# A change to a kernel

A Trainium2 kernel in raw Bass. Each change is traced through the code before it is run; then its result is given, and at the end why.

## The inputs

From the reference program:

~~~python
D_MODEL = 1024
BATCH = 1
SEQ = 1024
DEPTH = 1
N_MEM = 256
EPS = 1e-5
NEG_INF = -1e30
H_A = 8
HD_A = 64
D_A = H_A * HD_A
WIN_DIL = ((128, 1), (512, 4), (2048, 16))
BLK = 128
D_B = D_MODEL - D_A
S5_CH = 16
S5_G = D_B // S5_CH
S5_P = 64
D_IN = 3 * D_A + D_B
NUM_BUCKETS = 32
REL_MAX_DIST = 2048
H_X = 4
HD_X = 128
D_X = H_X * HD_X
N_EXPERTS = 32
TOP_K = 4
D_FF = D_MODEL
SWIGLU_ALPHA = 1.702
SWIGLU_LIMIT = 7.0
MOE_BLOCK = 128
kernel_name = "hybrid_dilated_s5_moe_trunk"
_drawn_inputs = setup_inputs
def setup_inputs(seed: int = 0) -> dict:
    key = jax.random.key(seed)
    ks = iter(jax.random.split(key, 40))
    def nrm(shape, scale):
        return scale * jax.random.normal(next(ks), shape, jnp.float32)
    def gain(shape):
        return 1.0 + nrm(shape, 0.01)
    L = DEPTH
    n_idx = jnp.arange(S5_P, dtype=jnp.float32)
    return {
        "x": nrm((BATCH, SEQ, D_MODEL), 1.0),
        "mem": nrm((BATCH, N_MEM, D_MODEL), 1.0),
        "rel_bias": nrm((NUM_BUCKETS, H_A), 0.2),
        "norm_mix": gain((L, D_MODEL)),
        "w_in": nrm((L, D_MODEL, D_IN), D_MODEL ** -0.5),
        "s5_a_re": -0.5 + nrm((L, S5_G, S5_P), 0.01),
        "s5_a_im": math.pi * n_idx + nrm((L, S5_G, S5_P), 0.01),
        "s5_b_re": nrm((L, S5_G, S5_P, S5_CH), (2 * S5_CH) ** -0.5),
        "s5_b_im": nrm((L, S5_G, S5_P, S5_CH), (2 * S5_CH) ** -0.5),
        "s5_c_re": nrm((L, S5_G, S5_CH, S5_P), (2 * S5_P) ** -0.5),
        "s5_c_im": nrm((L, S5_G, S5_CH, S5_P), (2 * S5_P) ** -0.5),
        "s5_log_dt": jax.random.uniform(next(ks), (L, S5_G), jnp.float32,
                                        math.log(1e-3), math.log(1e-1)),
        "s5_d": nrm((L, D_B), 1.0),
        "w_glu": nrm((L, D_B, D_B), D_B ** -0.5),
        "b_glu": nrm((L, D_B), 0.01),
        "g_out_attn": gain((L, D_A)),
        "g_out_ssm": gain((L, D_B)),
        "w_out": nrm((L, D_MODEL, D_MODEL), D_MODEL ** -0.5),
        "norm_xattn": gain((L, D_MODEL)),
        "norm_mem": gain((L, D_MODEL)),
        "w_xq": nrm((L, D_MODEL, D_X), D_MODEL ** -0.5),
        "w_xkv": nrm((L, D_MODEL, 2 * D_X), D_MODEL ** -0.5),
        "w_xo": nrm((L, D_X, D_MODEL), D_X ** -0.5),
        "norm_moe": gain((L, D_MODEL)),
        "w_router": nrm((L, D_MODEL, N_EXPERTS), D_MODEL ** -0.5),
        "b_router": nrm((L, N_EXPERTS), 0.01),
        "w1": nrm((L, N_EXPERTS, D_MODEL, 2 * D_FF), D_MODEL ** -0.5),
        "b1": nrm((L, N_EXPERTS, 2 * D_FF), 0.01),
        "w2": nrm((L, N_EXPERTS, D_FF, D_MODEL), D_FF ** -0.5),
        "b2": nrm((L, N_EXPERTS, D_MODEL), 0.01),
        "norm_final": gain((D_MODEL,)),
    }
def setup_inputs(seed=0):
    import zlib
    import numpy as np
    out = dict(_drawn_inputs(seed))
    spreads = {}
    factors = {'s5_a_re': 64.0,
     'b_glu': 5.786,
     'g_out_attn': 3.736,
     'g_out_ssm': 3.739,
     'norm_xattn': 8.0,
     'norm_mem': 8.0,
     'b1': 64.0,
     'b2': 64.0,
     'norm_final': 30.762,
     'norm_moe': 8.0,
     'b_router': 8.0}
    for name, (base, spread) in spreads.items():
        noise = np.random.default_rng([zlib.crc32(name.encode()), seed]).standard_normal(out[name].shape)
        drawn = base * np.exp(spread * noise) if base else spread * noise
        out[name] = __import__('jax').numpy.asarray(drawn.astype(out[name].dtype))
    for name, factor in factors.items():
        out[name] = (out[name] * factor).astype(out[name].dtype)
    return out
~~~

## The kernel

This version passes the check below. Parts that the changes do not touch are left out, as marked.

~~~python
import math
from collections import namedtuple
from contextlib import ExitStack
import numpy as np
import concourse.bass as bass
from concourse import mybir
F32 = mybir.dt.float32
I32 = mybir.dt.int32
U32 = mybir.dt.uint32
ACT = mybir.ActivationFunctionType
ALU = mybir.AluOpType
AX = mybir.AxisListType
P = 128
E = 32
D = 1024
S = 1024
NB = S // P
KC = D // P
# ... lines 19 to 26 left out
CH = 16
G = D_B // CH
ST = 64
T = 8
J = S // T
N_MEM, H_X, HD_X = 256, 4, 128
TOPK, F = 4, 1024
LIMIT, ALPHA = 7.0, 1.702
# ... lines 35 to 46 stand in the diff
ONEHOT_ROWS = NUM_BUCKETS + 1
def shape_constants():
    r = np.arange(64) - 31
    near = [P * delta - 4 * r - (e - 3) for e in range(7) for delta in (1, 0)]
# ... lines 51 to 65 left out
        self.eng, self.sem, self.n = eng, sem, 0
# ... lines 67 to 72 left out
def memory(nc, ctx):
    m = {}
    def at(name, kib, shape, dt=F32):
        t = nc.alloc_sbuf_tensor_at(name, shape, dt, offset=BASE + int(kib * KB))
        m[name] = t
        return t
# ... lines 79 to 203 left out
    at("gate_l", 51, [P, WIN])
    places = [8 * i if i < 6 else 64 + 8 * (i - 6) for i in range(RING)]
    m["we"] = [at(f"we{i}", kib, [P, KC, WIN]) for i, kib in enumerate(places)]
    at("xT", 130, [P, KC, WIN])
    at("actT", 138, [P, KC, WIN])
    at("act", 146, [P, 2, 512])
# ... lines 210 to 215 stand in the diff
    at("need_any", 55, [1, 1], I32)
    at("held_f", 55.125, [1, E])
    at("mask", 55.25, [P, 2])
    at("gx", 55.28125, [P, 3, 2], I32)
    at("sx", 55.3125, [P, 3, 2], I32)
    at("gs", 55.34375, [P, 3, 2])
# ... lines 222 to 234 left out
    m["ps"] = ctx.enter_context(nc.psum_tensor("ps", [P, 8, 512], F32))
    m["w_in"] = [nc.alloc_semaphore(name=f"we_in{i}") for i in range(RING)]
# ... lines 237 to 239 left out
def root(nc, m, ch, col, width, n=1):
    cols = slice(col, col + n)
# ... lines 242 to 244 left out
def phase_abc(nc, block, m, a, sem):
    x_in = [sem(f"x_in{b}") for b in range(NB)]
    mem_in, par_in, c_in, b_in, gain_in, mix_in, bn_in, oh_in = (
        sem(n) for n in ("mem_in", "par_in", "c_in", "b_in", "gain_in", "mix_in", "bn_in", "oh_in"))
    wa_in = [sem(f"wa_in{i}") for i in range(6)]
    line_out, skewed, u_out, U_in, zero_ok, pad_out, k_out, m1_in = (
        sem(n) for n in ("line_out", "skewed", "u_out", "U_in", "zero_ok", "pad_out", "k_out", "m1_in"))
# ... lines 252 to 256 left out
        sem(n) for n in ("lam_ok", "lam_act", "lam_inv", "s5_step", "prep_ok", "tables_ok", "bt_ok", "cp_step"))
    scan_step, ones_row = sem("scan_step"), sem("ones_row")
    scored, maxed, exped, den_step, divided, probs_t, near_ok, far_t, far_ok, valued, squares, normed = (
        sem(n) for n in ("scored", "maxed", "exped", "den_step", "divided", "probs_t", "near_ok", "far_t", "far_ok", "valued", "squares", "normed"))
# ... lines 261 to 265 left out
    banks, at = [], {}
    def plan(name, who):
        at[name] = len(banks)
        banks.append(who)
    for half in range(2):
# ... lines 271 to 305 left out
    def first(b):
# ... lines 307 to 313 left out
    def _(sp):
        def rows_in(b):
# ... lines 316 to 411 left out
        for half in range(2):
# ... lines 413 to 499 left out
    def _(dve):
# ... lines 501 to 531 left out
        wide = [P, G, CH]
# ... lines 533 to 624 left out
        def divide(t):
            lo = first(tiles[t][1])
            dve.wait_ge(exped, 2 * t + 2)
            cols = slice(2 * (t % 4), 2 * (t % 4) + 2)
# ... lines 629 to 850 left out
    def _(pool):
# ... lines 852 to 928 left out
        for dst, half, part, sign in ((F12[up, 0], up, 0, 1.0), (F12[dn, 0], dn, 1, -1.0), (F12[up, 1], up, 1, -1.0),
                                      (F12[dn, 1], dn, 0, -1.0)):
            ch.link(ts(dst, Pw[half, :, part, :], sign, None, ALU.mult))
        for dst, half, part, sign in ((G12[up, 0], up, 0, 1.0), (G12[dn, 0], dn, 1, 1.0), (G12[up, 1], up, 1, -1.0),
                                      (G12[dn, 1], dn, 0, 1.0)):
            ch.link(ts(dst, Pw[half, 0:T, part, :], sign, None, ALU.mult))
        for part in range(2):
            ch.link(nc.gpsimd.tensor_copy(m.a8[:, part, :], Pw[:, T, 0, :]))
        for dst, half, sign in ((m.a8[up, 2], up, 1.0), (m.a8[dn, 2], dn, -1.0), (m.a8[up, 3], up, -1.0), (m.a8[dn, 3], dn, 1.0)):
            ch.link(ts(dst, Pw[half, T, 1, :], sign, None, ALU.mult))
        pool.sem_inc(tables_ok, 1)
        wide = [P, G, CH]
# ... lines 941 to 976 left out
def phase_d(nc, block, m, a, sem):
# ... lines 978 to 981 left out
        sem(n) for n in ("gelued", "sq_b", "sq_h", "rooted_d", "step_pool", "step_dve", "step_act"))
    summed = sem("summed")
    gated, scaled_b, h_ready, xn_ready, maxed_x, exped_x, px_ready, y_added = (
        sem(n) for n in ("gated", "scaled_b", "h_ready", "xn_ready", "maxed_x", "exped_x", "px_ready", "y_added"))
    groups, at = [], {}
    def plan(name, count, by):
        at[name] = len(groups)
        groups.extend(by if isinstance(by, list) else [by] * count)
    both = ["act", "dve"]
# ... lines 991 to 1025 left out
        half, k = divmod(i, 8)
# ... lines 1027 to 1052 left out
    def _(pe):
        count = [0]
# ... lines 1055 to 1105 left out
        for half in range(2):
# ... lines 1107 to 1147 left out
    def _(dve):
# ... lines 1149 to 1196 left out
        def softmax_front(blk):
            cols = slice(4 * (blk % 2), 4 * (blk % 2) + 4)
# ... lines 1199 to 1204 left out
        def softmax_back(blk):
            cols = slice(4 * (blk % 2), 4 * (blk % 2) + 4)
# ... lines 1207 to 1305 left out
def phase_e(nc, block, m, a, sem):
# ... lines 1307 to 1320 left out
    def _(sp):
        sp.dma_start(a.acc_dram[0:S].rearrange("(b p) d -> p b d", p=P), m.h[:]).then_inc(acc_out, 16)
        sp.dma_start(a.acc_dram[S:S + WIN].rearrange("(b p) d -> p b d", p=P), m.h[:, 0:WIN // P]).then_inc(acc_out, 16)
        for half in range(2):
            if half:
                sp.wait_ge(xn3, 4)
            sp.dma_start(a.xn_dram[512 * half:512 * half + 512].rearrange("(b p) d -> p b d", p=P), (m.xn, m.xnb)[half][:]).then_inc(xn_out, 16)
        sp.wait_ge(acc_out, 32)
        sp.wait_ge(xn_out, 32)
        sp.wait_ge(xn3, 4)
# ... lines 1331 to 1337 stand in the diff
    def _(act):
        act.dma_start(m.wr[:], a.w_router.rearrange("(k p) n -> p k n", p=P)).then_inc(wr_in, 16)
        act.dma_start(m.br[:], a.b_router.rearrange("(n a) -> n a", a=1)).then_inc(wr_in, 16)
        for i in range(0, 16, 2):
            half, k = divmod(i, 8)
# ... lines 1343 to 1347 left out
    def _(pe):
        for half in range(2):
# ... lines 1350 to 1361 left out
        for half in range(2):
# ... lines 1363 to 1375 left out
        nc.tensor.matmul(bank(RK + 1)[:, 0:NB * E], m.ones[:], mask, start=True, stop=True).then_inc(filled, 1)
# ... lines 1377 to 1381 left out
    def _(dve):
# ... lines 1383 to 1391 left out
        for half in range(2):
            dve.wait_ge(filled, LG + half + 1)
            v.tensor_scalar(m.logitT[:, half * 512:(half + 1) * 512], bank(LG + half)[0:E, :], m.br[:], None, ALU.add).then_inc(e_dve, 1)
# ... lines 1395 to 1466 left out
    def _(pool):
# ... lines 1468 to 1471 left out
        g.iota(m.iota_w[:], [[1, WIN]], base=0, channel_multiplier=0, allow_small_or_imprecise_dtypes=True).then_inc(consts, 1)
        g.iota(m.tok1[:], [[P, NB]], base=1, channel_multiplier=1, allow_small_or_imprecise_dtypes=True)
        g.iota(m.rev[:], [[-1, E]], base=E - 1, channel_multiplier=0, allow_small_or_imprecise_dtypes=True).then_inc(consts, 1)
        g.iota(m.at_row[:], [[P, NB]], base=0, channel_multiplier=1, allow_small_or_imprecise_dtypes=True).then_inc(consts, 1)
# ... lines 1476 to 1479 left out
        g.iota(m.dumpid[:], [[0, WIN // 2], [P, 2]], base=DUMP + 1, channel_multiplier=1, allow_small_or_imprecise_dtypes=True).then_inc(consts, 1)
# ... lines 1481 to 1483 left out
def piece_source(a, s, i, e):
    if SLOT_WIDTH[s] > P:
        if i < 8:
            lo = F * (i % 2) + WIN * (i // 2)
            src = a.w1[bass.ds(e, 1), :, lo:lo + WIN]
        else:
            lo = WIN * (i - 8)
            src = a.w2[bass.ds(e, 1), :, lo:lo + WIN]
        return src.rearrange("o (k p) n -> p (o k) n", p=P)
    if i < 8:
        c, part, half = i // 4, i // 2 % 2, i % 2
        src = a.w1[bass.ds(e, 1), 512 * half:512 * half + 512, F * part + 512 * c:F * part + 512 * c + 512]
    else:
        half, n = divmod(i - 8, 2)
# ... lines 1498 to 1521 stand in the diff
        sem(n) for n in ("l2_full", "l2_dve", "o_ready", "idx_ok", "col_ok", "init_f", "need_ok"))
    more = {n: sem("more_" + n) for n in ("idx", "in", "xt", "xc", "w", "row", "l1", "glu", "sig", "act", "at", "ac", "l2", "o", "out", "free", "seen")}
    groups, at = [], {}
    def plan(name, who):
        at[name] = len(groups)
        groups.append(who)
    def plan_x(s):
        for half in range(tiles_of[s]):
# ... lines 1530 to 1545 stand in the diff
        if groups[g] == "out":
            s, i = next(name[1:] for name in at if at[name] == g)
# ... lines 1548 to 1570 stand in the diff
            eng.wait_ge(l2_full, l2_before[s] + (2 * (i - 8) + 2 if wide[s] else i - 7))
    def out_ready(s, half):
# ... lines 1573 to 1603 stand in the diff
                    sp.reg_load(left, m.need[0:1, bass.ds(s * NB + w, 1)])
                    with sp.If(sp.snap(left, min_val=0, max_val=1) > 0):
                        e = sp.snap(reg, min_val=0, max_val=E - 1)
                        n = sp.snap(count, min_val=0, max_val=E * NB)
                        sp.wait_ge(more["free"], n + 1)
                        load_rows(sp, m, a, NARROW, e, more["row"])
                        for i in range(PIECES):
                            sp.dma_start(piece_view(m, NARROW, i), piece_source(a, NARROW, i, e)).then_inc(more["w"], 16)
                        sp.reg_add(count, count, 1)
                    sp.reg_mov(left, 0)
            sp.reg_mov(count, 0)
        sp.reg_mov(flag, 0)
    @block.gpsimd
# ... lines 1617 to 1627 stand in the diff
                    q = out_tile(s - 3, half)
                    pool.wait_ge(scattered[q % 2], 16 * (q // 2 + 1))
# ... lines 1630 to 1635 stand in the diff
            if wide[s]:
                g.tensor_copy(m.b1s[:, c, :], m.b1T[:, bass.ds(e * 16, 16)]).then_inc(col_ok, 1)
                g.tensor_copy(m.b2s[:, c, :], m.b2T[:, bass.ds(e * KC, KC)]).then_inc(col_ok, 1)
        def gather(s):
            for half in range(tiles_of[s]):
                q, rows = tile0[s] + half, P if half == 0 else rest[s]
# ... lines 1642 to 1647 stand in the diff
            for half in range(tiles_of[s]):
                q, rows = out_tile(s, half), P if half == 0 else rest[s]
                pool.wait_ge(o_ready, out_ready(s, half))
                if half == 0 and s:
                    before = out_tile(s - 1, tiles_of[s - 1] - 1)
# ... lines 1653 to 1673 stand in the diff
        pool.reg_load(flag, m.need_any[0:1, 0:1])
        with pool.If(pool.snap(flag, min_val=0, max_val=1) > 0):
            count, left = pool.alloc_register("count_pool"), pool.alloc_register("left_pool")
            pool.reg_mov(count, 0)
            with pool.Fori(0, E) as s:
                with pool.Fori(0, NB) as w:
                    pool.reg_load(left, m.need[0:1, bass.ds(s * NB + w, 1)])
                    with pool.If(pool.snap(left, min_val=0, max_val=1) > 0):
                        n = pool.snap(count, min_val=0, max_val=E * NB)
                        pool.wait_ge(more["idx"], n * 2 + 2)
                        pool.sem_inc(more["seen"], 1)
                        pool.indirect_dma_start(m.xg0[:], None, a.xn_dram, bass.IndirectOffsetOnAxis(m.gx[:, 0, 0:1], 0),
                                                bounds_check=last_token, oob_is_err=False).then_inc(more["in"], 16)
                        pool.wait_ge(more["o"], n * 2 + 2)
                        pool.sem_inc(more["seen"], 1)
                        pool.indirect_dma_start(a.acc_dram, bass.IndirectOffsetOnAxis(m.sx[:, 0, 0:1], 0), m.orow0[:], None,
                                                bounds_check=last_row, oob_is_err=True, compute_op=ALU.add).then_inc(more["out"], 16)
# ... lines 1691 to 1697 left out
    def _(pe):
# ... lines 1699 to 1703 left out
            emit(t_bank(n)).then_inc(t_full, 1)
            group[0] += 1
        def x_in(s):
# ... lines 1707 to 1712 stand in the diff
                            k = 4 * quarter + i
                            last = nc.tensor.transpose(out[:, P * i:P * i + P], xg[q % 2][:, k * P:(k + 1) * P], m.ident[:])
                        return last
                    put(emit)
        def rows_out(s, half):
            if half == 0:
                pe.wait_ge(l2_dve, l2_dve_before[s + 1])
# ... lines 1720 to 1724 left out
                put(emit)
        def x_ready(s):
            for half in range(tiles_of[s]):
# ... lines 1728 to 1755 stand in the diff
                    if c == 1 and part == 0:
# ... lines 1757 to 1779 stand in the diff
            elif s:
                pe.wait_ge(o_ready, o_before[s])
        def act_in(s, c):
            pe.wait_ge(acted, acts_before[s] + c + 1)
# ... lines 1784 to 1788 left out
        def broad(s):
            W = SLOT_WIDTH[s]
            x_ready(s)
            for j in range(JF):
                bank = m.ps[:, j % 4, :]
                if j >= 4:
                    pe.wait_ge(l1_free, free_before[s] + j - 3)
                elif j == 0 and s:
                    pe.wait_ge(l1_free, free_before[s])
                for part in range(2):
                    i = 2 * (j // 2) + part
                    if j % 2 == 0:
                        piece_ready(s, i)
                    view = piece_view(m, s, i)
                    for k in range(KC):
                        last = nc.tensor.matmul(bank[:, part * WIN:part * WIN + W], view[:, k, (j % 2) * P:(j % 2 + 1) * P], m.xT[:, k, 0:W],
                                                start=(k == 0), stop=(k == KC - 1))
# ... lines 1806 to 1812 stand in the diff
                if j % 2 == 0 and ks[0] == 0:
                    piece_ready(s, i)
                view = piece_view(m, s, i)
                for k in ks:
                    last = nc.tensor.matmul(m.ps[:, 4 + j % 2, 0:W], view[:, k, (j % 2) * P:(j % 2 + 1) * P], m.actT[:, k, 0:W],
                                            start=(k == 0), stop=(k == KC - 1))
                if ks[-1] == KC - 1:
                    last.then_inc(l2_full, 1)
            second_free(s)
            pe.wait_ge(acted, acts_before[s] + 3)
            second(0, range(6))
            second(1, range(6))
            pe.wait_ge(acted, acts_before[s] + 4)
            second(0, range(6, KC))
            second(1, range(6, KC))
# ... lines 1828 to 1836 stand in the diff
        pe.reg_load(flag, m.need_any[0:1, 0:1])
        with pe.If(pe.snap(flag, min_val=0, max_val=1) > 0):
            count, left = pe.alloc_register("count_pe"), pe.alloc_register("left_pe")
            pe.reg_mov(count, 0)
            with pe.Fori(0, E) as s:
                with pe.Fori(0, NB) as w:
                    pe.reg_load(left, m.need[0:1, bass.ds(s * NB + w, 1)])
                    with pe.If(pe.snap(left, min_val=0, max_val=1) > 0):
# ... lines 1845 to 1851 left out
                        pe.wait_ge(more["row"], n * 96 + 96)
                        pe.wait_ge(more["w"], n * 16 * PIECES + 16 * PIECES)
# ... lines 1854 to 1857 left out
                        for i in range(8):
                            c, part, half = i // 4, i // 2 % 2, i % 2
# ... lines 1860 to 1877 left out
                        pe.reg_add(count, count, 1)
                    pe.reg_mov(left, 0)
            pe.reg_mov(count, 0)
        pe.reg_mov(flag, 0)
    @block.vector
# ... lines 1883 to 1888 stand in the diff
        v.memset(m.crow[:], 0.0).then_inc(init_f, 1)
        def x_out(s):
            W = SLOT_WIDTH[s]
            for half in range(tiles_of[s]):
                g = at[("X", s, half, 0)]
                dve.wait_ge(t_full, g + 1)
                cols = P if half == 0 else rest[s]
# ... lines 1896 to 1903 left out
        def narrow(s):
            for c in range(2):
                sg, glu, lin = m.sg[:, c, :], m.glu[:, c, :], m.lin[:, c, :]
                if acts_before[s] + c > 1:
                    dve.wait_ge(acted, acts_before[s] + c - 1)
                dve.wait_ge(l1_full, l1_before[s] + 4 * c + 2)
                v.tensor_scalar(glu, m.ps[:, c, :], LIMIT, None, ALU.min).then_inc(glu_ok, 1)
                dve.wait_ge(l1_full, l1_before[s] + 4 * c + 4)
                v.tensor_scalar(lin, m.ps[:, 2 + c, :], LIMIT + 1, 1.0 - LIMIT, ALU.min, ALU.max).then_inc(l1_free, 1)
                dve.wait_ge(swished, acts_before[s] + c + 1)
# ... lines 1914 to 1918 left out
        def broad(s):
            C, col = SLOT_WIDTH[s], s % 3
            dve.wait_ge(col_ok, 2 * wide[:s + 1].count(True))
            def front(j):
                bank, b, i = m.ps[:, j % 4, :], (j // 2) % 2, j % 2
                if i == 0 and acts_before[s] + j // 2 > 1:
                    dve.wait_ge(acted, acts_before[s] + j // 2 - 1)
                dve.wait_ge(l1_full, l1_before[s] + j + 1)
                v.tensor_scalar(m.glu[:, b, i * WIN:i * WIN + C], bank[:, 0:C], m.b1s[:, col, j:j + 1], LIMIT, ALU.add, ALU.min).then_inc(glu_ok, 1)
                v.tensor_scalar(m.lin[:, b, i * WIN:i * WIN + C], bank[:, WIN:WIN + C], m.b1s[:, col, JF + j:JF + j + 1], LIMIT + 1, ALU.add, ALU.min).then_inc(l1_free, 1)
            def pair(t, b):
                return t[:, b, :].rearrange("p (i w) -> p i w", i=2)[:, :, 0:C]
            def back(p):
                b = p % 2
                sg, glu, lin = pair(m.sg, b), pair(m.glu, b), pair(m.lin, b)
                dve.wait_ge(swished, acts_before[s] + p + 1)
                link(v.tensor_tensor(sg, sg, glu, ALU.mult))
                v.scalar_tensor_tensor(out=m.actT[:, 2 * p:2 * p + 2, 0:C], in0=lin, scalar=1.0 - LIMIT, in1=sg, op0=ALU.max, op1=ALU.mult).then_inc(acted, 1)
# ... lines 1937 to 1943 left out
        def second(s, C, col):
            if s and wide[s - 1]:
                dve.wait_ge(t_full, at[("O", s - 1, 3)] + 1)
            for j in range(KC):
                dve.wait_ge(l2_full, l2_before[s] + j + 1)
                v.tensor_scalar(m.outT[:, j, 0:C], m.ps[:, 4 + j % 2, 0:C], m.b2s[:, col, j:j + 1], None, ALU.add).then_inc(l2_dve, 1)
        v.tensor_scalar(lin_bias, lin_bias, 1.0, None, ALU.add).then_inc(init_f, 1)
# ... lines 1951 to 1955 left out
        link(v.tensor_tensor(m.over[:], m.held_f[:].unsqueeze(2).to_broadcast([1, E, NB]), m.lim[:], ALU.is_gt))
        link(v.scalar_tensor_tensor(out=m.lim[:], in0=start, scalar=float(P), in1=width, op0=ALU.add, op1=ALU.is_gt))
        link(v.tensor_tensor(m.over[:], m.over[:], m.lim[:], ALU.mult))
# ... lines 1959 to 1973 stand in the diff
        dve.reg_load(flag, m.need_any[0:1, 0:1])
# ... lines 1975 to 1981 stand in the diff
                dve.reg_load(reg, m.slot_e[0:1, bass.ds(s, 1)])
                with dve.Fori(0, NB) as w:
                    dve.reg_load(left, m.need[0:1, bass.ds(s * NB + w, 1)])
                    with dve.If(dve.snap(left, min_val=0, max_val=1) > 0):
                        n = dve.snap(count, min_val=0, max_val=E * NB)
                        col = dve.snap(reg, min_val=0, max_val=E - 1) * NB + w
                        dve.wait_ge(more["free"], n + 1)
                        held, mv = m.mask[:, 0:1], m.mask[:, 1:2]
                        v.tensor_copy(m.gs[:, 0, 0:1], m.gate_l[:, bass.ds(col, 1)]).then_inc(more["glu"], 1)
                        v.tensor_tensor(held, m.at_row[:, bass.ds(w, 1)], m.widths[:, bass.ds(s, 1)], ALU.is_lt).then_inc(more["glu"], 1)
                        v.tensor_tensor(mv, m.dumpid[:, 0:1], m.idx_s[:, bass.ds(col, 1)], ALU.subtract).then_inc(more["glu"], 1)
# ... lines 1993 to 1996 left out
                        v.tensor_tensor(m.gx[:, 0, 0:1], held, m.idx_g[:, bass.ds(col, 1)], ALU.add).then_inc(more["idx"], 1)
                        v.tensor_tensor(m.sx[:, 0, 0:1], mv, m.idx_s[:, bass.ds(col, 1)], ALU.add).then_inc(more["idx"], 1)
# ... lines 1999 to 2003 left out
                        for c in range(2):
                            v.tensor_scalar(m.glu[:, c, :], m.ps[:, c, :], LIMIT, None, ALU.min).then_inc(more["glu"], 1)
# ... lines 2006 to 2019 left out
    def _(act):
        def x_out(s):
            for half in range(tiles_of[s]):
                g = at[("X", s, half, 1)]
                act.wait_ge(t_full, g + 1)
                cols = P if half == 0 else rest[s]
# ... lines 2026 to 2029 left out
        def rows_out(s, half):
            q, rows = out_tile(s, half), P if half == 0 else rest[s]
            if q >= 2:
                act.wait_ge(scattered[q % 2], 16 * (q // 2))
            act.wait_ge(idx_ok, 3 * s + 3)
            for quarter in range(2):
                g = at[("O", s, 2 * half + quarter)]
                act.wait_ge(t_full, g + 1)
                nc.scalar.activation(orow[q % 2][0:rows, quarter * 512:(quarter + 1) * 512], t_bank(g)[0:rows, :], ACT.Identity,
                                     scale=m.gs[0:rows, s % 3, half:half + 1]).then_inc(o_ready, 1)
        def swish(s, p, C):
            if acts_before[s] + p > 1:
                act.wait_ge(acted, acts_before[s] + p - 1)
            src, dst = m.glu[:, p % 2, :], m.sg[:, p % 2, :]
            if wide[s]:
                act.wait_ge(glu_ok, glu_before[s] + 2 * p + 2)
                src, dst = (t.rearrange("p (i w) -> p i w", i=2)[:, :, 0:C] for t in (src, dst))
            else:
# ... lines 2048 to 2066 stand in the diff
                    swish(s, c, P)
                    if c == 0 and s and wide[s - 1]:
                        rows_out(s - 1, 0)
                        rows_out(s - 1, 1)
# ... lines 2071 to 2077 stand in the diff
                    act.wait_ge(scattered[q % 2], 16 * (q // 2))
                act.wait_ge(idx_ok, 3 * s + 3)
                for n in range(2):
                    act.wait_ge(l2_full, l2_before[s] + n + 3)
                    nc.scalar.activation(orow[q % 2][:, n * 512:(n + 1) * 512], m.ps[:, 4 + n, :], ACT.Identity,
                                         scale=m.gs[:, s % 3, 0:1]).then_inc(o_ready, 1)
# ... lines 2084 to 2086 left out
        with act.If(act.snap(flag, min_val=0, max_val=1) > 0):
            count, left = act.alloc_register("count_act"), act.alloc_register("left_act")
            act.reg_mov(count, 0)
            with act.Fori(0, E) as s:
                with act.Fori(0, NB) as w:
                    act.reg_load(left, m.need[0:1, bass.ds(s * NB + w, 1)])
                    with act.If(act.snap(left, min_val=0, max_val=1) > 0):
# ... lines 2094 to 2097 left out
                        for r in range(2):
                            nc.scalar.activation(m.orow0[:, r * 512:(r + 1) * 512], m.ps[:, 4 + r, :], ACT.Identity,
                                                 scale=m.gs[:, 0, 0:1]).then_inc(more["o"], 1)
# ... lines 2101 to 2104 left out
def phase_g(nc, block, m, a, sem):
# ... lines 2106 to 2108 left out
    def _(sp):
        for b in range(NB):
            sp.dma_start(m.fin[:, b], a.acc_dram[b * P:(b + 1) * P]).then_inc(f_in[b], 16)
# ... lines 2112 to 2139 left out
def hybrid_trunk_kernel(nc, aps):
    aps = dict(aps, **{name: nc.dram_tensor(name, shape, F32).ap() for name, shape in _SCRATCH.items()})
    a = namedtuple("Arrays", aps)(**aps)
    with ExitStack() as ctx:
        ctx.enter_context(nc.allow_non_contiguous_dma(reason="gains and parameters stand by column, a few KB in all"))
        m = memory(nc, ctx)
        for phase in PHASES:
            held = []
            def sem(name):
                held.append(nc.alloc_semaphore(name=name))
                return held[-1]
# ... lines 2151 to 2179 left out
~~~

## The check

Each version is built for the chip and then run in the instruction-level simulator with its race detector on. The run must end, and the outputs must be finite and agree with the reference within bounds. A version can fail by a data race, a semaphore race, a deadlock, NaN or inf, wrong values, a read of memory that it has not written, or a refusal by the build. The simulator fills memory that was never written with NaN and refuses most reads of bytes that still belong to an earlier tile. The race detector takes semaphore waits and drains, with what follows from them, as order. Queue order serves between TensorE's matmuls and transposes, except in the row-tile case below; on another engine it does not order a compute instruction's write after an earlier compute instruction's read, whatever the distance. It also counts as data races, when nothing orders them, two engines on one PSUM bank and 32-partition quadrant, reads included; two matmuls from different row tiles of one tiling mode into one bank and quadrant; and two Pool instructions in which different Q7 cores both read or both write the same 16 partitions, the cores being counted from each operand's start partition. A wait on an engine's compute instruction covers its earlier compute instructions. Most reads of SBUF or PSUM bytes last written under another tensor's name are refused, padding included.

## Change 1, to the kernel above

~~~diff
--- before.py
+++ after.py
@@ -35,12 +35,14 @@
 LINE, FAR_LINE, BIAS = 1280, 896, 448
 WIN = 256
 NWIN = S // WIN
-RANK_WIDTH = (256, 224, 200, 168, 164, 164, 160, 160, 160, 156, 144, 136, 136, 132) + (P,) * 18
-RANK = tuple(r for i in range(14) for r in (i, 31 - i)) + (17, 16, 15, 14)
-SLOT_WIDTH = tuple(RANK_WIDTH[r] for r in RANK)
+RANK_WIDTH = (256, 224, 200, 168, 164, 164, 160, 160, 160, 156, 144, 136, 136, 132) + (P,) * 16 + (64, 64)
+SLOTS = ((0,), (30, 31)) + tuple((r,) for i in range(1, 14) for r in (i, 30 - i)) + ((16,), (15,), (14,))
+SLOT_WIDTH = tuple(RANK_WIDTH[r[0]] if len(r) == 1 else P for r in SLOTS)
+NS = len(SLOTS)
 PIECES, RING = 12, 14
 PRELOADED = PIECES
-NARROW = E - 1
+PIECE0 = tuple(PIECES * sum(len(r) for r in SLOTS[:s]) for s in range(NS + 1))
+NARROW = NS - 1
 DUMP = S
 KB = 1024
 BASE = 16640
@@ -210,6 +212,8 @@
     at("outT", 150, [P, KC, WIN])
     at("orow0", 158, [P, D])
     at("orow1", 162, [P, D])
+    at("high", 168, [P, WIN])
+    at("sel", 169, [P, P])
     at("lim", 52, [1, E, NB])
     at("over", 53, [1, E, NB])
     at("need", 54, [1, E * NB], I32)
@@ -1331,7 +1335,7 @@
         sp.wait_ge(filled, 18)
         sp.wait_ge(sorted_ok, 1)
         first = sp.alloc_register("expert_first")
-        sp.reg_load(first, m.slot_e[0:1, RANK[0]:RANK[0] + 1])
+        sp.reg_load(first, m.slot_e[0:1, SLOTS[0][0]:SLOTS[0][0] + 1])
         for i in range(PRELOADED):
             load_piece(sp, m, a, 0, i, sp.snap(first, min_val=0, max_val=E - 1))
     @block.scalar
@@ -1498,24 +1502,26 @@
         src = a.w2[bass.ds(e, 1), 512 * half:512 * half + 512, 512 * n:512 * n + 512]
     return src.rearrange("o (k p) n -> p (o k) n", p=P)
 def piece_view(m, s, i):
-    tile = m.we[(PIECES * s + i) % RING]
+    tile = m.we[(PIECE0[s] + i) % RING]
     return tile[:] if SLOT_WIDTH[s] > P else tile[:].rearrange("p k n -> p (k n)").rearrange("p (k n) -> p k n", n=512)
 def load_piece(sp, m, a, s, i, e):
-    n = PIECES * s + i
-    return sp.dma_start(piece_view(m, s, i), piece_source(a, s, i, e)).then_inc(m.w_in[n % RING], 16)
-def load_rows(sp, m, a, s, e, sem):
+    n = PIECE0[s] + i
+    return sp.dma_start(piece_view(m, s, i), piece_source(a, s, i // len(SLOTS[s]), e)).then_inc(m.w_in[n % RING], 16)
+def load_rows(sp, m, a, s, e, sem, row=0):
     for r in range(4):
-        sp.dma_start(m.brow[32 * r:32 * r + 1, s % 2, :], a.b1[bass.ds(e, 1), 512 * r:512 * r + 512]).then_inc(sem, 16)
+        sp.dma_start(m.brow[32 * r + row:32 * r + row + 1, s % 2, :], a.b1[bass.ds(e, 1), 512 * r:512 * r + 512]).then_inc(sem, 16)
     for r in range(2):
-        sp.dma_start(m.crow[32 * r:32 * r + 1, s % 2, :], a.b2[bass.ds(e, 1), 512 * r:512 * r + 512]).then_inc(sem, 16)
+        sp.dma_start(m.crow[32 * r + row:32 * r + row + 1, s % 2, :], a.b2[bass.ds(e, 1), 512 * r:512 * r + 512]).then_inc(sem, 16)
 def phase_f(nc, block, m, a, sem):
     wide = [w > P for w in SLOT_WIDTH]
+    paired = [len(r) == 2 for r in SLOTS]
     rest = [w - P for w in SLOT_WIDTH]
     tiles_of = [2 if x else 1 for x in wide]
-    tile0 = [sum(tiles_of[:s]) for s in range(E + 1)]
+    tile0 = [sum(tiles_of[:s]) for s in range(NS + 1)]
     JF = F // P
     row_in = [sem("row_in0"), sem("row_in1")]
     gathered, scattered = [sem("gathered0"), sem("gathered1")], [sem("scattered0"), sem("scattered1")]
+    high_in, low_ok, pair_in, pair_out = sem("high_in"), sem("low_ok"), sem("pair_in"), sem("pair_out")
     rows_done, t_full, t_act, t_dve = (sem(n) for n in ("rows_done", "t_full", "t_act", "t_dve"))
     l1_full, l1_free, glu_ok, swished, acted, step_f = (sem(n) for n in ("l1_full", "l1_free", "glu_ok", "swished", "acted", "step_f"))
     l2_full, l2_dve, o_ready, idx_ok, col_ok, init_f, need_ok = (
@@ -1530,16 +1536,16 @@
             plan(("X", s, half, 0), "dve")
             plan(("X", s, half, 1), "act")
     plan_x(0)
-    for s in range(E):
+    for s in range(NS):
         if s and wide[s - 1]:
             for i in range(4):
                 plan(("O", s - 1, i), "out")
         if not wide[s]:
             plan(("A", s, 0), "act")
             plan(("A", s, 1), "act")
-        if s + 1 < E:
+        if s + 1 < NS:
             plan_x(s + 1)
-    taken = [at[("X", s, half, 1)] + 1 for s in range(E) for half in range(tiles_of[s])]
+    taken = [at[("X", s, half, 1)] + 1 for s in range(NS) for half in range(tiles_of[s])]
     def t_bank(g):
         return m.ps[:, 6 + g % 2, :]
     def t_copied(eng, g):
@@ -1548,23 +1554,25 @@
             eng.wait_ge(o_ready, o_before[s] + i + 1)
         else:
             eng.wait_ge(t_act if groups[g] == "act" else t_dve, groups[:g + 1].count(groups[g]))
-    l1_of = [JF] * E
+    l1_of = [JF] * NS
     free_of = [JF if x else 2 for x in wide]
-    free_before = [sum(free_of[:s]) for s in range(E + 1)]
-    l1_before = [sum(l1_of[:s]) for s in range(E + 1)]
+    free_before = [sum(free_of[:s]) for s in range(NS + 1)]
+    l1_before = [sum(l1_of[:s]) for s in range(NS + 1)]
     acts_of = [4 if x else 2 for x in wide]
-    acts_before = [sum(acts_of[:s]) for s in range(E + 1)]
+    acts_before = [sum(acts_of[:s]) for s in range(NS + 1)]
     l2_of = [KC if x else 4 for x in wide]
-    l2_before = [sum(l2_of[:s]) for s in range(E + 1)]
-    l2_dve_before = [sum(KC if x else 0 for x in wide[:s]) for s in range(E + 1)]
-    narrow_before = [wide[:s].count(False) for s in range(E + 1)]
+    l2_before = [sum(l2_of[:s]) for s in range(NS + 1)]
+    l2_dve_before = [sum(KC if x else 0 for x in wide[:s]) for s in range(NS + 1)]
+    narrow_before = [wide[:s].count(False) for s in range(NS + 1)]
     rows_of = [4 if x else 2 for x in wide]
-    o_before = [sum(rows_of[:s]) for s in range(E + 1)]
+    o_before = [sum(rows_of[:s]) for s in range(NS + 1)]
     xg, orow = (m.xg0, m.xg1), (m.orow0, m.orow1)
     def out_tile(s, half):
         return tile0[s] + half
+    rows_in = [6 * sum(len(SLOTS[t]) for t in range(s + 1) if not wide[t] and t % 2 == s % 2) for s in range(NS)]
     def piece_used(eng, n):
-        s, i = divmod(n, PIECES)
+        s = max(t for t in range(NS) if PIECE0[t] <= n)
+        i = (n - PIECE0[s]) // len(SLOTS[s])
         if i < 8:
             eng.wait_ge(l1_full, l1_before[s] + (2 * (i // 2) + 2 if wide[s] else i + 1))
         else:
@@ -1573,31 +1581,41 @@
         return o_before[s] + 2 * (half + 1)
     @block.sync
     def _(sp):
-        regs = [sp.alloc_register("expert_sp0"), sp.alloc_register("expert_sp1")]
-        sp.wait_ge(init_f, 5)
-        for s in range(E):
-            reg = regs[s % 2]
-            sp.reg_load(reg, m.slot_e[0:1, RANK[s]:RANK[s] + 1])
-            e = sp.snap(reg, min_val=0, max_val=E - 1)
+        regs = [sp.alloc_register(f"expert_sp{i}") for i in range(4)]
+        sp.dma_start(m.high[ST:P], m.gate_l[0:ST]).then_inc(high_in, 16)
+        sp.wait_ge(init_f, 6)
+        for s in range(NS):
+            experts = []
+            for i, rank in enumerate(SLOTS[s]):
+                reg = regs[2 * (s % 2) + i]
+                sp.reg_load(reg, m.slot_e[0:1, rank:rank + 1])
+                experts.append(sp.snap(reg, min_val=0, max_val=E - 1))
             if not wide[s]:
                 held = [t for t in range(s) if not wide[t] and t % 2 == s % 2]
                 if held:
                     sp.wait_ge(rows_done, 2 * narrow_before[held[-1] + 1])
-                load_rows(sp, m, a, s, e, row_in[s % 2])
-            for i in range(PIECES):
-                n = PIECES * s + i
+                for i, e in enumerate(experts):
+                    load_rows(sp, m, a, s, e, row_in[s % 2], 2 * i)
+            if s == 0:
+                for r in range(4):
+                    sp.dma_start(m.sel[32 * r:32 * r + 1, 0:ST], m.ones[0:1, 0:ST]).then_inc(high_in, 16)
+                    sp.dma_start(m.sel[32 * r + 2:32 * r + 3, ST:P], m.ones[0:1, ST:P]).then_inc(high_in, 16)
+                for r in (2, 3):
+                    sp.dma_start(m.sel[32 * r + 1:32 * r + 2, :], m.ones[0:1, :]).then_inc(high_in, 16)
+            for i in range(PIECES * len(experts)):
+                n = PIECE0[s] + i
                 if n < PRELOADED:
                     continue
                 if n >= RING:
                     piece_used(sp, n - RING)
-                load_piece(sp, m, a, s, i, e)
+                load_piece(sp, m, a, s, i, experts[i % len(experts)])
         flag = sp.alloc_register("more_sp")
         sp.wait_ge(need_ok, 4)
         sp.reg_load(flag, m.need_any[0:1, 0:1])
         with sp.If(sp.snap(flag, min_val=0, max_val=1) > 0):
             count, reg, left = sp.alloc_register("count_sp"), sp.alloc_register("expert_sp"), sp.alloc_register("left_sp")
             sp.reg_mov(count, 0)
-            piece_used(sp, PIECES * E - 1)
+            piece_used(sp, PIECE0[NS] - 1)
             with sp.Fori(0, E) as s:
                 sp.reg_load(reg, m.slot_e[0:1, bass.ds(s, 1)])
                 with sp.Fori(0, NB) as w:
@@ -1617,11 +1635,14 @@
     def _(pool):
         g = nc.gpsimd
         last_row, last_token = pool.to_reg(S + WIN - 1), pool.to_reg(S - 1)
-        regs = [pool.alloc_register("expert_pool0"), pool.alloc_register("expert_pool1")]
+        regs = [pool.alloc_register(f"expert_pool{i}") for i in range(4)]
         def columns(s):
-            reg = regs[s % 2]
-            pool.reg_load(reg, m.slot_e[0:1, RANK[s]:RANK[s] + 1])
-            e = pool.snap(reg, min_val=0, max_val=E - 1)
+            experts = []
+            for i, rank in enumerate(SLOTS[s]):
+                reg = regs[2 * (s % 2) + i]
+                pool.reg_load(reg, m.slot_e[0:1, rank:rank + 1])
+                experts.append(pool.snap(reg, min_val=0, max_val=E - 1))
+            e = experts[0]
             if s >= 3:
                 pool.wait_ge(o_ready, o_before[s - 2])
                 for half in range(tiles_of[s - 3]):
@@ -1630,6 +1651,19 @@
                 if wide[s - 3]:
                     pool.wait_ge(l2_dve, l2_dve_before[s - 2])
             c = s % 3
+            if paired[s] or (s and paired[s - 1]):
+                pool.wait_ge(idx_ok, 3 * s)
+                if any(wide[:s]):
+                    pool.wait_ge(col_ok, 2 * wide[:s].count(True))
+            if paired[s]:
+                pool.wait_ge(high_in, 16 * 11)
+                for i, x in enumerate(experts):
+                    g.tensor_copy(m.gx[:, c, i:i + 1], m.idx_g[:, bass.ds(x * NB, 1)]).then_inc(idx_ok if i else low_ok, 1)
+                    g.tensor_copy(m.sx[:, c, i:i + 1], m.idx_s[:, bass.ds(x * NB, 1)]).then_inc(idx_ok if i else low_ok, 1)
+                g.tensor_copy(m.gs[0:ST, c, 0:1], m.gate_l[0:ST, bass.ds(e * NB, 1)]).then_inc(low_ok, 1)
+                pool.wait_ge(low_ok, 3 * paired[:s + 1].count(True))
+                g.tensor_copy(m.gs[ST:P, c, 0:1], m.high[ST:P, bass.ds(experts[1] * NB, 1)]).then_inc(idx_ok, 1)
+                return
             g.tensor_copy(m.gx[:, c, :], m.idx_g[:, bass.ds(e * NB, 2)]).then_inc(idx_ok, 1)
             g.tensor_copy(m.sx[:, c, :], m.idx_s[:, bass.ds(e * NB, 2)]).then_inc(idx_ok, 1)
             g.tensor_copy(m.gs[:, c, :], m.gate_l[:, bass.ds(e * NB, 2)]).then_inc(idx_ok, 1)
@@ -1642,6 +1676,11 @@
                 if q >= 2:
                     pool.wait_ge(t_full, taken[q - 2])
                 pool.wait_ge(idx_ok, 3 * s + 1)
+                if paired[s]:
+                    for i in range(2):
+                        pool.indirect_dma_start(xg[q % 2][ST * i:ST * i + ST, :], None, a.xn_dram, bass.IndirectOffsetOnAxis(m.gx[0:ST, s % 3, i:i + 1], 0),
+                                                bounds_check=last_token, oob_is_err=False).then_inc(gathered[q % 2] if i else pair_in, 16)
+                    continue
                 pool.indirect_dma_start(xg[q % 2][0:rows, :], None, a.xn_dram, bass.IndirectOffsetOnAxis(m.gx[0:rows, s % 3, half:half + 1], 0),
                                         bounds_check=last_token, oob_is_err=False).then_inc(gathered[q % 2], 16)
         def scatter(s):
@@ -1653,21 +1692,28 @@
                     for p in (before, before - 1)[:tiles_of[s - 1]]:
                         pool.wait_ge(scattered[p % 2], 16 * (p // 2 + 1))
                 pool.wait_ge(idx_ok, 3 * s + 2)
+                if paired[s]:
+                    pool.indirect_dma_start(a.acc_dram, bass.IndirectOffsetOnAxis(m.sx[0:ST, s % 3, 0:1], 0), orow[q % 2][0:ST, :], None,
+                                            bounds_check=last_row, oob_is_err=True, compute_op=ALU.add).then_inc(pair_out, 16)
+                    pool.wait_ge(pair_out, 16 * paired[:s + 1].count(True))
+                    pool.indirect_dma_start(a.acc_dram, bass.IndirectOffsetOnAxis(m.sx[0:ST, s % 3, 1:2], 0), orow[q % 2][ST:P, :], None,
+                                            bounds_check=last_row, oob_is_err=True, compute_op=ALU.add).then_inc(scattered[q % 2], 16)
+                    continue
                 pool.indirect_dma_start(a.acc_dram, bass.IndirectOffsetOnAxis(m.sx[0:rows, s % 3, half:half + 1], 0), orow[q % 2][0:rows, :], None,
                                         bounds_check=last_row, oob_is_err=True, compute_op=ALU.add).then_inc(scattered[q % 2], 16)
-        pool.wait_ge(init_f, 5)
+        pool.wait_ge(init_f, 6)
         columns(0)
         gather(0)
         columns(1)
-        for s in range(E):
-            if s + 1 < E:
+        for s in range(NS):
+            if s + 1 < NS:
                 gather(s + 1)
             if s:
                 scatter(s - 1)
-            if s + 2 < E:
+            if s + 2 < NS:
                 columns(s + 2)
-        scatter(E - 1)
-        for q in (tile0[E] - 1, tile0[E] - 2):
+        scatter(NS - 1)
+        for q in (tile0[NS] - 1, tile0[NS] - 2):
             pool.wait_ge(scattered[q % 2], 16 * (q // 2 + 1))
         flag = pool.alloc_register("more_pool")
         pool.wait_ge(need_ok, 4)
@@ -1707,6 +1753,8 @@
             for half in range(tiles_of[s]):
                 q = tile0[s] + half
                 pe.wait_ge(gathered[q % 2], 16 * (q // 2 + 1))
+                if paired[s]:
+                    pe.wait_ge(pair_in, 16 * paired[:s + 1].count(True))
                 for quarter in range(2):
                     def emit(out):
                         for i in range(4):
@@ -1728,28 +1776,37 @@
                 for quarter in range(2):
                     t_copied(pe, at[("X", s, half, quarter)])
         def piece_ready(s, i):
-            n = PIECES * s + i
+            n = PIECE0[s] + i
             pe.wait_ge(m.w_in[n % RING], 16 * (n // RING + 1))
+        def rows_by_weights(s, i, bank, moved, half):
+            shared = len(SLOTS[s])
+            views = []
+            for x in range(shared):
+                piece_ready(s, shared * i + x)
+                views.append(piece_view(m, s, shared * i + x))
+            for k in range(4):
+                for x, view in enumerate(views):
+                    cols = slice(ST * x, ST * x + ST) if shared == 2 else slice(0, P)
+                    last = nc.tensor.matmul(m.ps[cols, bank, :], moved[:, 4 * half + k, cols], view[:, k, :], start=False,
+                                            stop=(half == 1 and k == 3), skip_group_check=True)
+            return last
         def narrow(s):
             x_ready(s)
             if s:
                 pe.wait_ge(l1_free, free_before[s])
-            loads = sum(1 for t in range(s) if not wide[t] and t % 2 == s % 2)
-            pe.wait_ge(row_in[s % 2], 16 * 6 * (loads + 1))
+            pe.wait_ge(row_in[s % 2], 16 * rows_in[s])
+            if paired[s]:
+                pe.wait_ge(high_in, 16 * 11)
             for r in range(4):
-                k = 2 if r >= 2 else 1
-                last = nc.tensor.matmul(m.ps[:, r, :], m.ones[32 * r:32 * r + k, :], m.brow[32 * r:32 * r + k, s % 2, :],
+                k = 3 if paired[s] else 2 if r >= 2 else 1
+                last = nc.tensor.matmul(m.ps[:, r, :], (m.sel if paired[s] else m.ones)[32 * r:32 * r + k, :], m.brow[32 * r:32 * r + k, s % 2, :],
                                         start=True, stop=False, skip_group_check=True)
             last.then_inc(rows_done, 1)
             for c in range(2):
                 for part in range(2):
                     for half in range(2):
                         i = 4 * c + 2 * part + half
-                        piece_ready(s, i)
-                        view = piece_view(m, s, i)
-                        for k in range(4):
-                            last = nc.tensor.matmul(m.ps[:, 2 * part + c, :], m.xT[:, 4 * half + k, 0:P], view[:, k, :], start=False,
-                                                    stop=(half == 1 and k == 3), skip_group_check=True)
+                        last = rows_by_weights(s, i, 2 * part + c, m.xT, half)
                         last.then_inc(l1_full, 1)
                     if c == 0 and s and wide[s - 1]:
                         rows_out(s - 1, part)
@@ -1757,23 +1814,19 @@
                         act_in(s, 0)
             second_free(s)
             for n in range(2):
-                last = nc.tensor.matmul(m.ps[:, 4 + n, :], m.ones[32 * n:32 * n + 1, :], m.crow[32 * n:32 * n + 1, s % 2, :],
+                k = 3 if paired[s] else 1
+                last = nc.tensor.matmul(m.ps[:, 4 + n, :], (m.sel if paired[s] else m.ones)[32 * n:32 * n + k, :], m.crow[32 * n:32 * n + k, s % 2, :],
                                         start=True, stop=False, skip_group_check=True)
             last.then_inc(rows_done, 1)
             for half in range(2):
                 if half:
                     act_in(s, 1)
-                    if s + 1 < E:
+                    if s + 1 < NS:
                         x_in(s + 1)
                 t_copied(pe, at[("A", s, half)])
                 for n in range(2):
                     i = 8 + 2 * half + n
-                    piece_ready(s, i)
-                    view = piece_view(m, s, i)
-                    for k in range(4):
-                        last = nc.tensor.matmul(m.ps[:, 4 + n, :], m.actT[:, 4 * half + k, 0:P], view[:, k, :], start=False,
-                                                stop=(half == 1 and k == 3), skip_group_check=True)
-                    last.then_inc(l2_full, 1)
+                    rows_by_weights(s, i, 4 + n, m.actT, half).then_inc(l2_full, 1)
         def second_free(s):
             if s and wide[s - 1]:
                 pe.wait_ge(l2_dve, l2_dve_before[s])
@@ -1806,7 +1859,7 @@
                 last.then_inc(l1_full, 1)
                 if j in (1, 3) and s and wide[s - 1]:
                     rows_out(s - 1, j // 2)
-            if s + 1 < E:
+            if s + 1 < NS:
                 x_in(s + 1)
             def second(j, ks):
                 i = 8 + j // 2
@@ -1828,9 +1881,9 @@
             for j in range(2, KC):
                 pe.wait_ge(l2_dve, l2_dve_before[s] + j - 1)
                 second(j, range(KC))
-        pe.wait_ge(init_f, 5)
+        pe.wait_ge(init_f, 6)
         x_in(0)
-        for s in range(E):
+        for s in range(NS):
             (broad if wide[s] else narrow)(s)
         flag = pe.alloc_register("more_pe")
         pe.wait_ge(need_ok, 4)
@@ -1883,6 +1936,7 @@
     def _(dve):
         v = nc.vector
         v.memset(m.outT[:], 0.0).then_inc(init_f, 1)
+        v.memset(m.sel[:], 0.0).then_inc(init_f, 1)
         v.memset(m.xg1[:], 0.0).then_inc(init_f, 1)
         lin_bias = m.b1T[:].rearrange("p (e h j) -> p e h j", h=2, j=JF)[:, :, 1, :]
         v.memset(m.brow[:], 1.0).then_inc(init_f, 1)
@@ -1959,15 +2013,15 @@
         v.tensor_copy(m.need[:], m.over[:].rearrange("p e w -> p (e w)")).then_inc(need_ok, 1)
         v.reduce_max(m.need_any[:], m.over[:].rearrange("p e w -> p (e w)"), AX.X).then_inc(need_ok, 1)
         x_out(0)
-        for s in range(E):
+        for s in range(NS):
             if wide[s]:
                 C, col = broad(s)
-                if s + 1 < E:
+                if s + 1 < NS:
                     x_out(s + 1)
                 second(s, C, col)
             else:
                 narrow(s)
-                if s + 1 < E:
+                if s + 1 < NS:
                     x_out(s + 1)
         flag = dve.alloc_register("more_dve")
         dve.wait_ge(need_ok, 4)
@@ -1975,7 +2029,7 @@
         with dve.If(dve.snap(flag, min_val=0, max_val=1) > 0):
             count, left, reg = dve.alloc_register("count_dve"), dve.alloc_register("left_dve"), dve.alloc_register("expert_dve")
             dve.reg_mov(count, 0)
-            for q in (tile0[E] - 1, tile0[E] - 2):
+            for q in (tile0[NS] - 1, tile0[NS] - 2):
                 dve.wait_ge(scattered[q % 2], 16 * (q // 2 + 1))
             dve.sem_inc(more["free"], 1)
             with dve.Fori(0, E) as s:
@@ -2048,19 +2102,19 @@
                 act.wait_ge(glu_ok, glu_before[s] + p + 1)
             nc.scalar.activation(dst, src, ACT.Sigmoid, scale=ALPHA).then_inc(swished, 1)
         glu_of = [JF if x else 2 for x in wide]
-        glu_before = [sum(glu_of[:s]) for s in range(E + 1)]
+        glu_before = [sum(glu_of[:s]) for s in range(NS + 1)]
         def act_out(s, c):
             g = at[("A", s, c)]
             act.wait_ge(t_full, g + 1)
             nc.scalar.activation(m.actT[:, 4 * c:4 * c + 4, 0:P], t_bank(g).rearrange("p (k t) -> p k t", t=P), ACT.Copy).then_inc(t_act, 1)
         x_out(0)
-        for s in range(E):
+        for s in range(NS):
             if wide[s]:
                 for p in range(4):
                     swish(s, p, SLOT_WIDTH[s])
                     if p < 2 and s and wide[s - 1]:
                         rows_out(s - 1, p)
-                if s + 1 < E:
+                if s + 1 < NS:
                     x_out(s + 1)
             else:
                 for c in range(2):
@@ -2071,7 +2125,7 @@
                     if c == 1:
                         act_out(s, 0)
                 act_out(s, 1)
-                if s + 1 < E:
+                if s + 1 < NS:
                     x_out(s + 1)
                 q = out_tile(s, 0)
                 if q >= 2:
~~~

### Trace

1. Hunks in order.
- Constants: `RANK_WIDTH` ends in `(64, 64)`; `SLOTS`, `NS`, `PIECE0` are new; `NARROW = NS - 1`.
- Memory: `high` at 168 KiB, `sel` at 169 KiB.
- Phase e preloads by `SLOTS[0][0]`.
- Helpers: ring index from `PIECE0`; `load_rows` takes a row.
- Phase f: new semaphores `high_in`, `low_ok`, `pair_in`, `pair_out`; bounds E become NS; `rows_in`, `piece_used`.
- SP: gate copy into `high`, rows of `sel`, two experts in slot 1.
- Pool: paired `columns`, `gather`, `scatter`.
- PE: `rows_by_weights`, K=3 bias matmuls.
- DVE: memset of `sel`; `init_f` goes from 5 to 6.
- ACT and the final tile waits: NS.

2. Slot table. `SLOTS` is (0), (30,31), then (i),(30-i) for i=1..13, then 16, 15, 14. That is 2+26+3 = 31 slots. The ranks met are 0, 30, 31, 1..13, 29..17, 16, 15, 14, each of the 32 once. Widths count 14+16+2 = 32. Slots 0, 2, ..., 26 are wide and slot 1 is the pair with width P. `PIECE0` is 0, 12, 36, 48, ..., `PIECE0[30]` = 372, `PIECE0[31]` = 384. Nothing is dropped or doubled.

3. Weight ring. Slot 1 owns pieces 12..35, and `i // len(SLOTS[s])` gives each source index twice, for experts 0 and 1 in turn, matching `shared * i + x` on PE. Piece 26 reuses piece 12: `piece_used` gives s=1, i=0 and waits for l1_full at `l1_before[1] + 1` = 9, raised by the last matmul that used 12 and 13. PE needs two pieces at a time from 14 slots, so loads cannot block one another. Piece 35 gives i=11 and l2_full `l2_before[1]+4`, which the last half supplies. Preloading is still 12 pieces of slot 0.

4. Bias rows. Is every one of the three contracted rows written? `v.memset(m.brow[:], 1.0)` and the `crow` memset cover all partitions; the pair's second expert goes to row 32r+2. `sel` is zero, then row 32r is ones for columns 0..63, row 32r+2 for columns 64..127, and row 32r+1 is ones only for r = 2, 3. So the +1 reaches only the linear banks 2 and 3, each expert's bias reaches its own 64 rows, and `crow` uses r = 0, 1 with a zero middle row. K=3 at partitions 0, 32, 64, 96 keeps both operands on one start, one row tile per bank. That is consistent.

5. `high_in` counts. One DMA for `high`, 4·2 + 2 = 10 for `sel`, total 11; both waits ask for 176, the full total. The Trainium skill warns on its DMA page that partial counts do not tell which bytes have landed; no partial value is waited on here. The `sel` DMAs follow `wait_ge(init_f, 6)`, and DVE raises outT, sel, xg1, brow, crow, lin_bias = 6. The memset is therefore ordered before them.

6. `row_in`. Slot 1 loads 12 rows: 6·2 = 12, wait 192. Slot 3: 18, wait 288; its loads follow `rows_done` ≥ 2, raised after both bias groups of slot 1. Slots 28 and 30 are even: 6 and 12. All agree with the DMAs issued.

7. PE pair. lhsT is `moved[:, k, 64x:64x+64]`, output partitions 64x..64x+63, both with K=128, so these are two column tiles in disjoint quadrants of one bank. The K=3 matmul with `start=True` wrote all 128 partitions and set the bits, so `start=False` accumulates. The increment is on the second expert's last matmul; the Trainium skill states on its TensorE page that matmuls complete in program order, so the first expert's are covered.

8. Pool columns(1). Do different Q7 cores touch the same partitions unordered? The `gs[ST:P]` copy starts at 64, so cores 0..3 serve 64..127, which cores 4..7 served in the full copies. The line `pool.wait_ge(low_ok, 3 * ...)` waits on the low `gs` copy, which follows the four full copies and covers them; slot 0's `b1s`/`b2s` are covered by the col_ok wait of 2. Afterwards columns(2) meets `paired[s - 1]` and waits idx_ok ≥ 6, the high copy itself. Both sides are closed.

9. idx_ok. Slot 1 adds exactly 3: gx of expert 1, sx of expert 1, gs high. Value 4 covers gx of expert 0, issued earlier; 5 covers both sx; 6 covers both gs halves. Slot 2 continues at 7, so `3*s+1` holds onward.

10. Gather and scatter. Slot 1 has q = 2, xg0. Both gathers follow `taken[0]`. PE waits gathered[0] ≥ 32 and pair_in ≥ 16. Offsets are `gx[0:64]` for both halves, since position p of an expert stands on partition p; destination 64+p matches `high[64+p] = gate_l[p]`. A token shared by both experts, or equal dump rows, would collide between two accumulates; the wait on `pair_out` ≥ 16 separates them, and scatter(2) waits scattered[0] ≥ 32. columns(4), reusing column 1, waits o_ready and scattered; the pair's gather is behind o_ready through PE.

11. Tail. tile0[31] = 45, so the last tiles are 44 and 43, on both parities. `piece_used(sp, 383)` is slot 30, i=11. In the spill loop `load_rows(..., NARROW, ...)` now uses row parity 0 rather than 1; whether PE's reading line follows NARROW is left out. The need test compares start+128 against width, so width 64 opens window 0 and `held` masks the first 64 rows; the source of `widths` is left out as well.

12. Memory. `high` is 1024 B at 168..169 KiB and `sel` 512 B to 169.5; `orow1` ends at 166. Other tensors placed there would be on left-out lines. `high` is read only on 64..127, the part DMAed, under its own name. `gate_l` is complete from the previous phase and only read here.

13. Weighing. No printed line yields a fault. The riskiest new access is the shifted `gs[ST:P]` copy among full Pool copies, closed by the `low_ok` wait and the idx_ok wait in columns(2). What remains is placement at 168 KiB and the spill path's hidden lines. The forecast is a pass.

Verdict before the run: it passes the check (chance of passing: 80 in 100).

### Result

The version failed with a data race.

~~~text
RaceCondition: Serialization hazard (Pool instruction with Q7 core 4 reading SBUF partitions 64-79 then Pool instruction with Q7 core 0 reading SBUF partitions 64-79): the earlier instruction completes at semaphore $116 >= 16 and engine Pool has only waited for $116 >= 0 when the current instruction issues; two Q7 cores both reading, or both writing, the same 16 SBUF partitions at the same time can corrupt data and hang the Pool engine (seen on trn2 hardware). Make the Pool engine wait for the earlier instruction's completion before it issues the current one.
Earlier instruction:
I-9494 :  PL DMACopy wait:S[idx_ok]>=1 out=[dt.float32@xg0_207_set:[[1024, 128], [1, 1024]]] in=[dt.float32@xn_dram_set:[[1024, 1024], [1, 1024]], dt.int32@gx_202_set:[[6, 128], [1, 1]], R[Pool_val_1023_9464]] queue=qPoolDynamic mode=Copy oob_is_err=False cce_op=AluOpType.bypass single_packet=False ant_dge_precooked=False  update:S[gathered0]+=16
Current instruction:
I-9530 :  PL TensorCopy out=[dt.float32@gs_204_set+386:[[6, 64], [1, 1]]] in=[dt.float32@high_194_set:R[Pool_tmp_9535][[256, 64], [1, 1]]]  update:S[idx_ok]++1
~~~

## Trying a fix

`$116` is `gathered0`, raised by the earlier instruction I-9494, the first DMA of `gather(0)`. It reads offsets from all 128 partitions of `gx`, so Q7 core 4 reads 64-79. `columns(1)` follows, and the change's new copy from `m.high[ST:P]` into `gs` (I-9530) starts at partition 64, so core 0 reads 64-79. The `low_ok` wait covers the Pool copies. It does not cover a DMA, which completes on its own semaphore, so `gathered0` still stands waited at 0. The second tile of slot 0 has the same overlap through `gathered1`, as `rest[0]` is 128. The repair must wait for both gathers before the shifted copy. The later side is covered: `gather(1)` reads offsets at 0-63 with cores 0-3, and `columns(2)` waits `idx_ok` 6 before full-width instructions return.

~~~diff
--- before.py
+++ after.py
@@ -1663,4 +1663,6 @@
                 g.tensor_copy(m.gs[0:ST, c, 0:1], m.gate_l[0:ST, bass.ds(e * NB, 1)]).then_inc(low_ok, 1)
                 pool.wait_ge(low_ok, 3 * paired[:s + 1].count(True))
+                for q in range(max(0, tile0[s] - 2), tile0[s]):
+                    pool.wait_ge(gathered[q % 2], 16 * (q // 2 + 1))
                 g.tensor_copy(m.gs[ST:P, c, 0:1], m.high[ST:P, bass.ds(experts[1] * NB, 1)]).then_inc(idx_ok, 1)
                 return
~~~

For slot 1 the loop gives q = 0 and 1, so Pool waits 16 on each gather semaphore. Both DMAs were issued before and need nothing later, so no deadlock follows, and the next increments come after these waits. No scatter is in flight yet. The remaining risk is what this early stop hid: the placement of `high` and `sel`, offset data operands of the pair's DMAs, and the spill path on left-out lines. Chance of passing: 77 in 100.

The patched version failed with a data race.

~~~text
RaceCondition: Serialization hazard (Pool instruction with Q7 core 0 reading SBUF partitions 64-79 then Pool instruction with Q7 core 4 reading SBUF partitions 64-79): the earlier instruction is Pool instruction #772 and engine Pool is only synchronized with Pool instructions through #771 when the current instruction issues; two Q7 cores both reading, or both writing, the same 16 SBUF partitions at the same time can corrupt data and hang the Pool engine (seen on trn2 hardware). Make the Pool engine wait for the earlier instruction's completion before it issues the current one.
Earlier instruction:
I-9532 :  PL TensorCopy out=[dt.float32@gs_204_set+386:[[6, 64], [1, 1]]] in=[dt.float32@high_194_set:R[Pool_tmp_9537][[256, 64], [1, 1]]]  update:S[idx_ok]++1
Current instruction:
[cut]
~~~

### A second try, on top of the first

The first fault is gone: I-9532, the copy from `m.high[ST:P]`, now issues and is the earlier instruction. The patch fell short on its later side. The copy is Pool instruction #772; the `low_ok` wait synchronizes Pool through #771, the low `gs` copy. The current instruction is cut. The next waits in `gather(1)` are `taken[0]` and `idx_ok` 4, and neither covers the copy, which raises `idx_ok` to 6; only `columns(2)` waits for 6. So the current instruction is likely a DMA of `gather(1)`, with its offset read counted beyond the 64 named rows, against what the first try assumed. The change's new copy, returning with no wait after it, sets this off. A wait for `3 * s + 3` directly behind it covers whatever Pool issues next, so it does not depend on the cut text.

~~~diff
--- before.py
+++ after.py
@@ -1666,4 +1666,5 @@
                     pool.wait_ge(gathered[q % 2], 16 * (q // 2 + 1))
                 g.tensor_copy(m.gs[ST:P, c, 0:1], m.high[ST:P, bass.ds(experts[1] * NB, 1)]).then_inc(idx_ok, 1)
+                pool.wait_ge(idx_ok, 3 * s + 3)
                 return
             g.tensor_copy(m.gx[:, c, :], m.idx_g[:, bass.ds(e * NB, 2)]).then_inc(idx_ok, 1)
~~~

Slot 0 raises `idx_ok` by 3 and the pair by 3 more, so the wait for 6 is met by copies already issued and cannot block. The shifted copy is then fenced on both sides. The risk is in what this stop hid: if data operands of the pair's DMAs count from partition 64 too, its second gather or scatter could be named next. The placement of `sel` and the spill path also remain unseen. Chance of passing: 76 in 100.

The patched version passed the check.

The run confirms the two fences around the copy from `m.high[ST:P]`: the gathers' completion before it and `idx_ok` 6 after it. It does not show which instruction met the copy in the second run; `gather(1)`, and its offsets counted beyond 64 rows, remain inference. The patch cures the fault and keeps the pair, giving up the copy's overlap with `gather(0)` and `gather(1)`; it was not run on a chip.

## Why change 1 failed

The deciding rule is given by the check: two Pool instructions in which different Q7 cores both read, or both write, the same 16 partitions need a completion wait or an explicit drain between them, the cores being counted from each operand's start partition. It holds on both sides of a shifted copy, whichever instruction comes first.

In the kernel before change 1 the Pool copies shown start at partition 0, so their cores line up with the gather's and no such wait was needed.

The hazard is real on trn2, so a chip is exposed to it.

The trace in hindsight. Step 8 asked the right question about the right instruction but listed only the Pool compute copies as partners. It closed on `pool.wait_ge(low_ok, 3 * ...)` with "Both sides are closed".

On the early side, the printed order `columns(0)`, `gather(0)`, `columns(1)` puts indirect DMAs with 128-partition `gx` operands just ahead. A wait on copies' semaphores says nothing of a DMA's own completion. On the late side, step 8 went straight to the wait in `columns(2)`, although `gather(1)` is issued before it. The second run showed that this side was open as well.

Step 10 looked at slot 1's gathers and scatters for data order, offsets and accumulate collisions, but not at which cores read the offsets. Step 13 then rested the forecast on step 8's closure, and its "No printed line yields a fault" was false: the printed order of `gather(0)` and `columns(1)` shows the first one. The counts of 11 for `high_in`, 6 for `init_f` and 3 per slot for `idx_ok` hold, and the patched version keeps them.

To carry over. When a Pool instruction is given an operand that starts at a nonzero partition, check it against every Pool instruction still in flight before it and every one issued after it up to the next covering wait, indirect DMAs with their offset operands included. Where both may read, or both may write, the same 16 partitions through different cores, require a wait for completion of the earlier one, or an explicit drain of Pool between them. For a DMA a wait on the copies' semaphores does not serve; a wait on its own semaphore does, or a wait on something that itself waited for it.
